# A change to a kernel

A Trainium2 kernel in raw Bass. Each change is traced through the code before it is run; then its result is given, and at the end why.

## The inputs

From the reference program:

~~~python
D_MODEL = 1024
BATCH = 1
SEQ = 1024
DEPTH = 1
DEC_BATCH = 8
DEC_SEQ = 4
PAST_LEN = 256
PAGE_SIZE = 128
HEAD_DIM = 64
N_HEADS = D_MODEL // HEAD_DIM
H_A = N_HEADS // 2
H_B = N_HEADS - H_A
KVH_B = 2
GROUP_B = H_B // KVH_B
IDX_HEADS = 8
IDX_DIM = 64
PATTERNS = ((128, 1), (512, 4), (2048, 16))
MAX_WINDOW = 2048
BAND = 128
TOPK_MAX = 256
QBLOCK = 128
ROPE_THETA = 500000.0
ROPE_DIM = HEAD_DIM // 4
D_FF = -(-8 * D_MODEL // (3 * 256)) * 256
EPS = 1e-6
PROJ_SIZES = (H_A * HEAD_DIM, H_A * HEAD_DIM, H_A * HEAD_DIM,
              H_B * HEAD_DIM, KVH_B * HEAD_DIM, KVH_B * HEAD_DIM,
              IDX_HEADS * IDX_DIM, IDX_DIM, IDX_HEADS)
PROJ_WIDTH = sum(PROJ_SIZES)
kernel_name = "hybrid_dilated_dsa_decoder_step"
_drawn_inputs = setup_inputs
def setup_inputs(seed: int = 0) -> dict:
    key = jax.random.key(seed)
    ks = jax.random.split(key, 24)
    f32 = jnp.float32
    n_pages = PAST_LEN // PAGE_SIZE
    n_pool = (5 * DEC_BATCH * n_pages + 3) // 4
    win_buf = min(MAX_WINDOW, PAST_LEN)
    nrm = lambda k, shape, scale=1.0: jax.random.normal(k, shape, f32) * scale
    gain = lambda k, shape: 1.0 + 0.02 * jax.random.normal(k, shape, f32)
    perm = jax.random.permutation(ks[8], n_pool)
    page_table = perm[:DEC_BATCH * n_pages].reshape(DEC_BATCH, n_pages).astype(jnp.int32)
    return {
        "x_prompt": nrm(ks[0], (BATCH, SEQ, D_MODEL)),
        "x_sample": nrm(ks[1], (DEC_BATCH, DEC_SEQ, D_MODEL)),
        "state_win_k": nrm(ks[2], (DEPTH, DEC_BATCH, win_buf, H_A, HEAD_DIM)),
        "state_win_v": nrm(ks[3], (DEPTH, DEC_BATCH, win_buf, H_A, HEAD_DIM)),
        "cache_k": nrm(ks[4], (DEPTH, n_pool, PAGE_SIZE, KVH_B, HEAD_DIM)),
        "cache_v": nrm(ks[5], (DEPTH, n_pool, PAGE_SIZE, KVH_B, HEAD_DIM)),
        "cache_idx_k": nrm(ks[6], (DEPTH, n_pool, PAGE_SIZE, IDX_DIM)),
        "page_table": page_table,
        "c_prompt": nrm(ks[7], (BATCH, D_MODEL)),
        "c_sample": nrm(ks[9], (DEC_BATCH, D_MODEL)),
        "w_ada": nrm(ks[10], (DEPTH, D_MODEL, 6 * D_MODEL), 0.5 * D_MODEL ** -0.5),
        "b_ada": nrm(ks[11], (DEPTH, 6 * D_MODEL), 0.02),
        "norm1_g": gain(ks[12], (DEPTH, D_MODEL)),
        "w_in": nrm(ks[13], (DEPTH, D_MODEL, PROJ_WIDTH), D_MODEL ** -0.5),
        "q_norm_a": gain(ks[14], (DEPTH, HEAD_DIM)),
        "k_norm_a": gain(ks[15], (DEPTH, HEAD_DIM)),
        "q_norm_b": gain(ks[16], (DEPTH, HEAD_DIM)),
        "k_norm_b": gain(ks[17], (DEPTH, HEAD_DIM)),
        "w_out": nrm(ks[18], (DEPTH, D_MODEL, D_MODEL), D_MODEL ** -0.5),
        "norm2_g": gain(ks[19], (DEPTH, D_MODEL)),
        "w_gate_up": nrm(ks[20], (DEPTH, D_MODEL, 2 * D_FF), D_MODEL ** -0.5),
        "w_down": nrm(ks[21], (DEPTH, D_FF, D_MODEL), D_FF ** -0.5),
    }
def setup_inputs(seed=0):
    import zlib
    import numpy as np
    out = dict(_drawn_inputs(seed))
    spreads = {}
    factors = {'norm1_g': 2.882,
     'q_norm_a': 8.0,
     'k_norm_a': 3.037,
     'q_norm_b': 8.0,
     'k_norm_b': 2.856,
     'norm2_g': 8.0}
    for name, (base, spread) in spreads.items():
        noise = np.random.default_rng([zlib.crc32(name.encode()), seed]).standard_normal(out[name].shape)
        drawn = base * np.exp(spread * noise) if base else spread * noise
        out[name] = __import__('jax').numpy.asarray(drawn.astype(out[name].dtype))
    for name, factor in factors.items():
        out[name] = (out[name] * factor).astype(out[name].dtype)
    return out
~~~

## The kernel

This version passes the check below. Parts that the changes do not touch are left out, as marked.

~~~python
from contextlib import ExitStack
import numpy as np
import concourse.bass as bass
from concourse import mybir
F32 = mybir.dt.float32
F32R = mybir.dt.float32r
BF16 = mybir.dt.bfloat16
U32 = mybir.dt.uint32
U8 = mybir.dt.uint8
I32 = mybir.dt.int32
ALU = mybir.AluOpType
ACT = mybir.ActivationFunctionType
AX = mybir.AxisListType
P = 128
# ... lines 15 to 19 left out
NSAMP = NSEQ * TSEQ
TOK = SEQ + NSAMP
THIRD = TOK // 3
NTILE = SEQ // P
HD = 64
PAST = 256
NEWW = PAST + NSAMP
DFF = 2816
NF = DFF // P
EPS = 1e-6
NEG = -1e30
TOPK = 256
TOPK_S = (PAST + TSEQ) // 4
WCH = 256
IDXT = list(range(2, NTILE))
# ... lines 35 to 37 left out
def constants():
# ... lines 39 to 43 left out
    def count(d):
        n = ((d >= 0) & (d <= 128)).astype(np.float64)
        n += (d >= 0) & (d % 4 == 0) & (d <= 512)
        n += (d >= 0) & (d % 16 == 0) & (d <= 2048)
        return n
# ... lines 49 to 73 left out
    kk = np.full((P, 7), float(TOPK), np.float32)
# ... lines 75 to 96 left out
    def at(self, name, shape, dt, off):
        size = int(np.prod(shape[1:])) * {F32: 4, F32R: 4, BF16: 2, U32: 4, U8: 1, I32: 4}[dt]
        self.end = off + (size + 31) // 32 * 32
        assert self.end <= self.size, (name, self.end)
        return self.nc.alloc_sbuf_tensor_at(name, list(shape), dt, offset=self.base + off)
def build(nc, A):
    T = Tensors(nc)
    ctx = ExitStack()
    with ctx:
        def sem(name):
            return ctx.enter_context(nc.semaphore(name))
# ... lines 108 to 117 left out
        assert pers <= PERS_END, pers
# ... lines 119 to 125 left out
def front(nc, A, S):
    T, sem, bank, wide = S["T"], S["sem"], S["bank"], S["wide"]
# ... lines 128 to 134 left out
    tk = T.at("tk", [P, 3, 7], F32, T.end)
    cnt = T.at("cnt", [P, 7], F32, T.end)
    flag = T.at("flag", [P, 7], F32, T.end)
# ... lines 138 to 143 stand in the diff
    rs = T.at("rs", [P, 4, 4], F32, T.end)
    iw = T.at("iw", [P, NTILE + 1, 8], F32, T.end)
    headsel = T.at("headsel", [P, 8], F32, T.end)
# ... lines 147 to 155 left out
    valid = T.at("valid", [NSAMP, NEWW], F32, T.end)
    modn = T.at("modn", [P, 2, WCH], F32, T.end)
    assert T.end <= 25344, T.end
# ... lines 159 to 169 left out
    LB = T.end
# ... lines 171 to 180 left out
    iqn = T.at("iqn", [P, NTILE + 1, 512], F32, LB)
# ... lines 182 to 184 left out
    width = [(i + 1) * P for i in IDXT] + [NEWW]
    ioff = [sum(width[:a]) for a in range(7)]
    sco = T.at("sco", [P, sum(width)], F32, T.end)
    relu = T.at("relu", [P, 2, 1024], F32, WB)
    kk = T.at("kk", [P, NTILE, 2, HD], F32R, T.end)
    ll = T.at("ll", [P, NTILE, 2, HD], F32R, T.end)
# ... lines 191 to 193 left out
    assert T.end <= UB
    ikF = T.at("ikF", [P, TOK], F32, UB)
    assert T.end <= LB
    ikTs = T.at("ikTs", [HD, 2, NEWW], F32, UB)
    rlS = T.at("rlS", [P, 2, NEWW], F32, T.end)
    assert T.end <= LB, T.end
    sig = T.at("sig", [P, sum(width)], F32, LB)
    junk = T.at("junk", [P, sum(width)], U8, LB + 18432)
# ... lines 202 to 207 stand in the diff
            ("va", VA + 256, 256), ("qb", QB, 256), ("qb", QB + 256, 256), ("kv", KB, 256)]
    ada_at = 2 * D // WCH
    adas = [("ada", a * WCH, WCH) for a in range(6 * D // WCH)]
    order = adas[:ada_at] + CH
    rest = adas[ada_at:]
    for c in LATE:
        order.append(c)
        order += rest[:2]
        rest = rest[2:]
    assert not rest
# ... lines 218 to 222 left out
    NIDX = 3 * (NTILE + 1)
# ... lines 224 to 273 left out
    for u in range(NIDX, len(units)):
# ... lines 275 to 282 left out
    small_t = sem("small_t")
    small_e = sem("small_e")
    x_tr = sem("x_tr")
# ... lines 286 to 292 stand in the diff
    ada_mm = sem("ada_mm")
    ada_nat = sem("ada_nat")
    ada_tr = sem("ada_tr")
# ... lines 296 to 305 left out
    wlo_done = sem("wlo_done")
    unit_mm = sem("unit_mm")
    unit_read = sem("unit_read")
# ... lines 309 to 318 stand in the diff
    tr_out = sem("tr_out")
    tr_out_v = sem("tr_out_v")
    def by_act(x):
# ... lines 322 to 330 left out
    ikf_out = sem("ikf_out")
    sx_tr = sem("sx_tr")
# ... lines 333 to 339 stand in the diff
        (causal[:], A["causal"]), (rope[:], A["rope"]), (tk[:], A["topk"]), (modsel[:], A["modsel"]),
        (headsel[:], A["headsel"]), (valid[:], A["valid_s"]), (expand[:], A["expand"]), (pick[:], A["pick"]),
# ... lines 342 to 349 left out
    with nc.Block() as block:
        @block.sync
        def _(sp):
            def load_x(t):
                rows = P if t < NTILE else NSAMP
                if t >= 3:
                    sp.wait_ge(x_tr, 2 * (t - 2))
                    sp.wait_ge(x_ss, t - 2)
# ... lines 358 to 417 left out
        def _(pe):
# ... lines 419 to 469 left out
            def project(n, turns=()):
# ... lines 471 to 483 left out
                for t in range(NTILE + 1):
# ... lines 485 to 493 left out
                    elif u >= NIDX:
                        pe.wait_ge(unit_read, NIDX)
# ... lines 496 to 509 left out
                    mm.then_inc(unit_mm, 1)
                    if t < len(turns):
                        ada_turn(turns[t])
# ... lines 513 to 520 stand in the diff
                        mm = pe.transpose(bank[2 + x % 2][:, j * P:(j + 1) * P],
                                          src[:, 4 * (x % 2) + j].rearrange("p a d -> p (a d)").bitcast(F32),
                                          ident[:])
# ... lines 524 to 558 left out
            def sample_indexer():
# ... lines 560 to 563 left out
                              start=True, stop=True)
                for h in range(8):
                    pe.transpose(bank[2][0:HD, h * 32:h * 32 + 32], iqn[0:NSAMP, NTILE, h * HD:(h + 1) * HD],
# ... lines 567 to 584 stand in the diff
                pe.wait_ge(sx_relu, 2)
                for g in range(2):
                    mm = pe.matmul(bank[2][0:NSAMP, 0:NEWW], wsel[:, g, :], rlS[:, g, :],
                                   start=(g == 0), stop=(g == 1))
                mm.then_inc(sx_sc, 1)
            for step in START:
                if step[0] == "x":
                    turn_x(int(step[1:]))
                elif step == "small":
                    small()
                elif step == "rs":
                    spread_factors()
                else:
                    a = int(step[3:])
# ... lines 599 to 618 left out
        def _(act):
            def turned(t):
# ... lines 621 to 625 left out
                if t:
                    act.wait_ge(x_ss, t)
                act.activation(xsq[0:rows, :], xnat[0:rows, t % 3, :], ACT.Square,
                               accum_out=xss[0:rows, 0, t:t + 1]).then_inc(x_ss, 1)
# ... lines 630 to 634 left out
            def ada_bias(a):
                act.wait_ge(ada_tr, a + 1)
                for j in range(2):
                    last = act.activation(modT[:, 2 * a + j, :], ada_bank[a][1][:, 9 * j:9 * j + 9], ACT.Identity,
                                          bias=vecT[:, 2 * a + j:2 * a + j + 1])
                last.then_inc(ada_done, 1)
# ... lines 641 to 649 left out
            def root(u):
                if u >= 0 and normed(u):
                    act.wait_ge(unit_read, u + 1)
                    act.activation(sd[:, u % 4, 0:heads(u)], ss[:, u % 4, 0:heads(u)], ACT.Sqrt,
                                   scale=1.0 / HD, bias=EPS).then_inc(sd_ready, 1)
            def unit(u):
# ... lines 656 to 661 left out
                elif kd == "ik":
# ... lines 663 to 665 left out
                    act.activation(iw[0:rows, t, :], src[0:rows, P - 8:P], ACT.Copy,
                                   scale=float(8 ** -0.5 * HD ** -0.5)).then_inc(unit_read, 1)
                else:
                    if u - NIDX >= 4:
                        act.wait_ge(unit_st[u % 4], 16 * nst[u - 4])
                    last = act.activation(ubuf[:, u % 4, :], src[:, 0:256], ACT.Copy)
                    if normed(u):
                        for h in range(heads(u)):
                            cols = slice(h * HD, (h + 1) * HD)
                            last = act.activation(usq[:, u % 4, cols], src[:, cols], ACT.Square,
                                                  accum_out=ss[:, u % 4, h:h + 1])
                    last.then_inc(unit_read, 1)
            for step in START:
                if step[0] == "x":
                    turned(int(step[1:]))
                elif step == "small":
                    act.wait_ge(consts_in, NCONST)
                    act.activation(crow[:], crow[:], ACT.Silu).then_inc(c_silu, 1)
                elif step == "rs":
# ... lines 685 to 691 stand in the diff
            split_w(base)
            split_w(base + 1)
            act.wait_ge(scaled_x, 1)
            for th in range(3):
# ... lines 696 to 699 left out
                for k in range(KD):
                    act.wait_ge(xn_ready, th * KD + k + 1)
                    act.activation(xhi[:, k, cols], xnorm[:, k, cols], ACT.Identity, scale=sc1[:, k, 0:1],
                                   bias=modT[:, k, 0:1]).then_inc(xhi_done, 1)
# ... lines 704 to 715 left out
            act.wait_ge(unit_rope, rope_before[NIDX])
            act.wait_ge(unit_mm, NIDX)
            act.activation(kk[:], ikn[:, 0:NTILE, :].unsqueeze(2).to_broadcast([P, NTILE, 2, HD]),
                           ACT.Copy).then_inc(ik_split, 1)
# ... lines 720 to 739 left out
            for h in range(8):
                if h + 1 < 8:
                    iq_high(h + 1)
                for a, i in enumerate(IDXT):
                    act.wait_ge(ix_mm, n + 1)
                    if n >= 2:
                        act.wait_ge(ix_acc, n - 1)
                    L = (i + 1) * P
                    act.activation(relu[:, n % 2, 0:L], wide[n % 2][:, 0:L], ACT.Relu).then_inc(ix_relu, 1)
# ... lines 749 to 754 stand in the diff
                act.wait_ge(sx_mm, 4 * (g + 1))
                act.activation(rlS[:, g, :], wide[g][:, 0:NEWW], ACT.Relu).then_inc(sx_relu, 1)
            ns = [n for n in range(ada_at + 3, len(order))]
            act.wait_ge(sx_sc, 1)
            turns = []
            for n in ns:
                if n in ada_no:
                    ada_evac(ada_no[n])
                    turns.append(ada_no[n])
                else:
                    c = proj_no[n]
                    for t in range(NTILE + 1):
                        u = c * (NTILE + 1) + t
                        unit(u)
# ... lines 769 to 774 stand in the diff
            for a in turns:
                ada_bias(a)
        @block.gpsimd
        def _(pool):
# ... lines 779 to 783 left out
            def split_w(n):
# ... lines 785 to 787 left out
                pool.tensor_tensor(wlo[:, c % 2, :, 0:w], raw[:, n % 3, :, 0:w],
                                   whi[:, c % 2, :, 0:w].bitcast(F32), ALU.subtract).then_inc(wlo_done, 1)
            chain = [0]
            def link(ins):
                chain[0] += 1
                ins.then_inc(pl, 1)
            def rotate(u):
# ... lines 795 to 819 left out
                link(pool.tensor_tensor(a_, x[:, :, 0:16], cs, ALU.mult))
                link(pool.tensor_tensor(b_[:, :, 0:8], x[:, :, 8:16], s1, ALU.mult))
                link(pool.tensor_tensor(b_[:, :, 8:16], x[:, :, 0:8], s2, ALU.mult))
                pool.wait_ge(pl, chain[0])
                pool.tensor_tensor(x[:, :, 0:16], a_, b_, ALU.add).then_inc(unit_rope, 1)
# ... lines 825 to 828 left out
                rotate(u)
            split_w(base + 2)
            for u in range(9, NIDX):
# ... lines 832 to 838 stand in the diff
            def load_pages(s):
                for j in range(2):
                    page = pool.value_load(pages[0:1, 2 * s + j:2 * s + j + 1], min_val=0, max_val=n_pool - 1)
# ... lines 842 to 844 left out
            for h in range(8):
                pool.wait_ge(iq_hi, h + 1)
                pool.tensor_tensor(qst[:, h % 2, :, 1, :], iqn[:, 2:NTILE, h * HD:(h + 1) * HD],
                                   qst[:, h % 2, :, 0, :].bitcast(F32), ALU.subtract).then_inc(iq_lo, 1)
# ... lines 849 to 863 left out
        def _(v):
            chain = [0]
            def link(ins):
                chain[0] += 1
                ins.then_inc(dve, 1)
            def joined():
                v.wait_ge(dve, chain[0])
# ... lines 871 to 876 left out
            def ada_bias(a):
                v.wait_ge(small_e, 1)
                v.wait_ge(ada_tr, a + 1)
                v.tensor_tensor(modT[:, 2 * a:2 * a + 2, :], ada_bank[a][1][:, 0:18].rearrange("p (j n) -> p j n", j=2),
                                vecT[:, 2 * a:2 * a + 2].unsqueeze(2).to_broadcast([P, 2, 9]),
# ... lines 882 to 888 stand in the diff
                    rows = P if t < NTILE else NSAMP
                    if t >= 3:
                        v.wait_ge(rstd_mm, t - 2)
                    v.tensor_scalar(xdiag[0:rows, t % 3, :], ident[0:rows, :], xss[0:rows, 0, t:t + 1], None,
                                    ALU.mult).then_inc(x_diag, 1)
# ... lines 894 to 897 left out
            def scaled(th):
                cols = slice(th * THIRD, (th + 1) * THIRD)
                v.wait_ge(rstd_done, th + 1)
                for k in range(KD):
                    v.tensor_tensor(xnorm[:, k, cols], xT[:, k, cols], rstd[:, cols], ALU.mult).then_inc(xn_ready, 1)
            for step in START:
                if step[0] == "x":
                    turned(int(step[1:]))
                elif step == "small":
# ... lines 907 to 921 left out
            v.scalar_tensor_tensor(out=sc1[:], in0=modT[:, 8:16, :], scalar=1.0,
                                   in1=vecT[:, 48:56].unsqueeze(2).to_broadcast([P, KD, 9]),
                                   op0=ALU.add, op1=ALU.mult).then_inc(scaled_x, 1)
# ... lines 925 to 927 left out
            v.tensor_tensor(xs, xs, sc1[:, :, 1:9].unsqueeze(3).to_broadcast([P, KD, NSEQ, TSEQ]),
                            ALU.mult).then_inc(scaled_x, 1)
            v.wait_ge(scaled_x, 2)
            v.tensor_tensor(xs, xs, modT[:, 0:8, 1:9].unsqueeze(3).to_broadcast([P, KD, NSEQ, TSEQ]),
                            ALU.add).then_inc(scaled_x, 1)
            for th in range(3):
                cols = slice(th * THIRD, min((th + 1) * THIRD, SEQ))
                if th == 2:
                    v.wait_ge(scaled_x, 3)
                    v.wait_ge(xhi_done, 2 * KD + 1)
                    v.tensor_tensor(xlo[:, :, SEQ:TOK], xnorm[:, :, SEQ:TOK], xhi[:, :, SEQ:TOK].bitcast(F32),
                                    ALU.subtract).then_inc(xlo_done, 1)
                for k in range(KD + 1):
                    if k < KD:
                        v.wait_ge(xhi_done, th * KD + k + 1 + (th == 2))
                        v.tensor_scalar(xnorm[:, k, cols], xnorm[:, k, cols], sc1[:, k, 0:1], modT[:, k, 0:1],
                                        ALU.mult, ALU.add).then_inc(xn_mod, 1)
                    if k:
                        v.wait_ge(xn_mod, th * KD + k)
                        v.tensor_tensor(xlo[:, k - 1, cols], xnorm[:, k - 1, cols],
                                        xhi[:, k - 1, cols].bitcast(F32), ALU.subtract).then_inc(xlo_done, 1)
            n = 0
            v.wait_ge(unit_read, NIDX)
# ... lines 951 to 965 left out
            for h in range(8):
                for a, i in enumerate(IDXT):
# ... lines 968 to 970 left out
                    if h == 0:
                        v.tensor_scalar(dst, relu[:, n % 2, 0:L], iw[:, i, h:h + 1], None,
                                        ALU.mult).then_inc(ix_acc, 1)
                    else:
                        v.wait_ge(ix_acc, n - 5)
                        v.scalar_tensor_tensor(out=dst, in0=relu[:, n % 2, 0:L], scalar=iw[:, i, h:h + 1], in1=dst,
                                               op0=ALU.mult, op1=ALU.add).then_inc(ix_acc, 1)
# ... lines 978 to 983 left out
            v.tensor_copy(ikTs[:, 0, PAST:NEWW], bank[2][0:HD, 256:288])
            v.tensor_copy(ikTs[:, 1, PAST:NEWW], bank[2][0:HD, 256:288]).then_inc(sx_ev, 1)
            link(v.tensor_tensor(whead[:], bank[3][:, 0:16].rearrange("p (g h) -> p g h", g=2),
                                 headsel[:].unsqueeze(1).to_broadcast([P, 2, 8]), ALU.mult))
            joined()
            link(v.tensor_reduce(wrow[:], whead[:], AX.X, ALU.add))
            joined()
# ... lines 991 to 997 stand in the diff
                    v.wait_ge(sx_mm, s - 1)
                v.tensor_copy(ikTs[:, s % 2, 0:PAST], bank[2 + s % 2][0:HD, 0:PAST]).then_inc(sx_ev, 1)
            v.wait_ge(sx_sc, 1)
            v.tensor_tensor(sco[0:NSAMP, ioff[6]:ioff[6] + NEWW], bank[2][0:NSAMP, 0:NEWW], valid[:],
                            ALU.add).then_inc(ix_acc, 1)
            def tiles():
                for a in range(7):
                    rows = NSAMP if a == 6 else P
                    yield a, rows, ioff[a], width[a]
            steps = []
            def causal_scores():
                v.wait_ge(ix_acc, 49)
                for a in range(6):
                    d0 = ioff[a] + width[a] - P
                    link(v.tensor_tensor(sco[:, d0:d0 + P], sco[:, d0:d0 + P], causal[:], ALU.add))
# ... lines 1013 to 1019 stand in the diff
                                         accum_out=cnt[0:r, a:a + 1]))
            def orient():
                joined()
                link(v.tensor_tensor(flag[:], cnt[:], tk[:, 0, :], ALU.is_ge))
                joined()
                link(v.tensor_scalar(sgn[:], flag[:], 2.0, -1.0, ALU.mult, ALU.add))
# ... lines 1026 to 1031 stand in the diff
                for a, r, o, w in tiles():
                    for rep in range(2):
                        if a < 6:
                            d = sig[:, o + w - P:o + w]
                            link(v.tensor_tensor(d, d, causal[:], ALU.add))
                        else:
# ... lines 1038 to 1061 stand in the diff
                                     accum_out=cnt[0:r, a:a + 1]))
                link(v.tensor_scalar(selE[0:r, 0:w], sco[0:r, o:o + w], flag[0:r, a:a + 1], None, ALU.is_equal))
                joined()
                link(v.tensor_tensor(kp[0:r, a:a + 1], tk[0:r, 0, a:a + 1], cnt[0:r, a:a + 1], ALU.subtract))
                link(v.tensor_tensor_scan(sig[0:r, o:o + w], selE[0:r, 0:w], selE[0:r, 0:w], 0.0,
                                          ALU.add, ALU.bypass))
                joined()
                link(v.scalar_tensor_tensor(out=sig[0:r, o:o + w], in0=sig[0:r, o:o + w], scalar=kp[0:r, a:a + 1],
                                            in1=selE[0:r, 0:w], op0=ALU.is_le, op1=ALU.mult))
                joined()
                link(v.scalar_tensor_tensor(out=sig[0:r, o:o + w], in0=selG[0:r, 0:w], scalar=-1.0,
                                            in1=sig[0:r, o:o + w], op0=ALU.add, op1=ALU.add))
                joined()
# ... lines 1075 to 1085 stand in the diff
            def scale(u):
                if u >= NIDX and normed(u):
# ... lines 1088 to 1092 left out
                    v.tensor_tensor(x, x, rs[:, u % 4, 0:nh].unsqueeze(2).to_broadcast([P, nh, HD]),
                                    ALU.mult).then_inc(unit_norm, 1)
            for n in range(ada_at + 3, len(order)):
                if n in proj_no:
                    for t in range(NTILE + 1):
                        u = proj_no[n] * (NTILE + 1) + t
                        search(u - NIDX)
                        scale(u - 1)
            scale(len(units) - 1)
            assert not steps
            joined()
def attention(nc, A, S):
    T, sem, bank, wide = S["T"], S["sem"], S["bank"], S["wide"]
# ... lines 1106 to 1207 left out
    fbank, after, group_after = [], [], {}
# ... lines 1209 to 1244 left out
    with nc.Block() as block:
# ... lines 1246 to 1291 left out
        def _(pool):
# ... lines 1293 to 1296 left out
            def lows(h):
                pool.wait_ge(q_hi, h + 1)
                pool.tensor_tensor(qst[:, :, 1, :], qn[:, (h // 2) % 2, :, HD * (h % 2):HD * (h % 2) + HD],
                                   qst[:, :, 0, :].bitcast(F32), ALU.subtract).then_inc(q_lo, 1)
                r, cols = ksrc(h)
                if kbuild(h):
                    pool.wait_ge(k_hi, kb_before[h] + 1)
                    pool.tensor_tensor(lst[:], kn[r][:, :, cols].unsqueeze(2).to_broadcast([P, NTILE, 2, HD]),
                                       kst[:].bitcast(F32), ALU.subtract).then_inc(k_lo, 1)
            def low_v(h):
                r, cols = ksrc(h)
                if vbuild(h):
                    hi, lo = halves(h)
                    pool.wait_ge(v_hi, vb_before[h] + 1)
                    pool.tensor_tensor(vS[:, h % 2, :, lo], vn[r][:, :, cols],
                                       vS[:, h % 2, :, hi].bitcast(F32), ALU.subtract).then_inc(v_lo, 1)
# ... lines 1313 to 1329 left out
        def _(pe):
# ... lines 1331 to 1336 left out
            def fill(x):
# ... lines 1338 to 1340 left out
                if kind == "p":
                    i = a % NTILE
                    last = min(4 * b + 4, i + 1)
# ... lines 1344 to 1356 left out
            def scores(n):
                h, i = divmod(n, NTILE)
                if i == 0:
                    last = head_fills[h][-1] + 1
                    pe.wait_ge(act_out, act_before[last])
                    pe.wait_ge(dve_out, dve_before[last])
# ... lines 1363 to 1371 left out
            def values(h, g, j):
                nj = 4 * g + 4
                if j == 0:
                    last = step_fills[NTILE * h + 4 * g + 3][-1] + 1
                    pe.wait_ge(act_out, act_before[last])
                    pe.wait_ge(dve_out, dve_before[last])
# ... lines 1378 to 1403 left out
        def _(act):
# ... lines 1405 to 1452 left out
            for n in range(LAST):
                h, i = divmod(n, NTILE)
                if 1 <= n <= NSTEP:
# ... lines 1456 to 1460 left out
                    act.activation(prob[:, m % RING, 0:L], smx[:, m % 2, 0:L], ACT.Exp, scale=-1.0,
                                   bias=nmax[:, m % 4:m % 4 + 1],
                                   accum_out=rowsum[:, m // NTILE, m % NTILE:m % NTILE + 1]).then_inc(s_exp, 1)
# ... lines 1464 to 1477 left out
        def _(v):
            def evac(x):
# ... lines 1480 to 1483 left out
                if kind == "p":
# ... lines 1485 to 1490 left out
                    v.tensor_tensor(pL[g][:, 4 * b:4 * b + nb, i % 4, :],
                                    src[:, 0:nb * P].rearrange("p (j n) -> p j n", n=P),
                                    pH[g][:, 4 * b:4 * b + nb, i % 4, :].bitcast(F32),
                                    ALU.subtract).then_inc(dve_out, 1)
# ... lines 1495 to 1503 left out
            v.tensor_tensor(qst[:, :, 1, :], qn[:, 0, :, 0:HD], qst[:, :, 0, :].bitcast(F32),
                            ALU.subtract).then_inc(q_lo, 1)
            v.wait_ge(k_hi, 1)
            v.tensor_tensor(lst[:], kn[0][:, :, 0:HD].unsqueeze(2).to_broadcast([P, NTILE, 2, HD]),
                            kst[:].bitcast(F32), ALU.subtract).then_inc(k_lo, 1)
# ... lines 1509 to 1512 left out
            for n in range(LAST):
                h, i = divmod(n, NTILE)
                if n < NSTEP:
# ... lines 1516 to 1520 left out
                    v.tensor_tensor_reduce(smx[:, n % 2, 0:L], wide[n % 2][:, 0:L], mask, -(HD ** -0.5), 3e38,
                                           ALU.add, ALU.min, nmax[:, n % 4:n % 4 + 1]).then_inc(s_max, 1)
                for x in at_step[n]:
                    evac(x)
                for h, g, j in value_work[n]:
                    if j == 4 * g + 3:
                        hi, _ = halves(h)
                        v.wait_ge(o_low, 2 * h + g + 1)
                        v.tensor_tensor(oT[hi, h // 2, 512 * g:512 * g + 512], bank[g][hi, :], osum[hi, g, :],
                                        ALU.add).then_inc(o_out, 1)
def sample_attention(nc, A, S):
    T, sem, bank, wide = S["T"], S["sem"], S["bank"], S["wide"]
# ... lines 1533 to 1582 left out
    with nc.Block() as block:
# ... lines 1584 to 1619 left out
        def _(pe):
# ... lines 1621 to 1641 left out
            for g in range(2):
                pe.matmul(bank[2 + g][:, 0:NEWW], expand[:, g, :], mask_sb[:], start=True, stop=True).then_inc(mm_m, 1)
# ... lines 1644 to 1713 left out
        def _(act):
# ... lines 1715 to 1720 left out
            for x in range(4):
                act.wait_ge(mx, x + 1)
                act.activation(pr[:, x, :], smx[:, x, :], ACT.Exp, scale=-1.0, bias=nmax[:, x:x + 1],
                               accum_out=lsum[:, x:x + 1]).then_inc(ex, 1)
        @block.vector
        def _(v):
            v.reciprocal(rinv[:], rowsum[:]).then_inc(inv, 1)
            def scale_rows(u):
                p, g = divmod(u, 2)
                v.wait_ge(spread, u + 1)
                v.tensor_tensor(oT[:, p, 512 * g:512 * g + 512], oT[:, p, 512 * g:512 * g + 512], bank[0][:],
                                ALU.mult).then_inc(scaled, 1)
# ... lines 1733 to 1738 left out
            for h in range(8):
                c, half = h % 4, h // 4
                last = v.tensor_copy(qb[HD * half:HD * half + HD, :, h, :],
                                     bank[0][HD * half:HD * half + HD, 128 + c * 32:160 + c * 32]
                                     .rearrange("p (n t) -> p n t", t=TSEQ))
            last.then_inc(qe, 1)
            v.wait_ge(kt, 2)
            for r in range(4):
                v.tensor_copy(kTa[:, r, :, PAST:NEWW], bank[1][:, 0:128].rearrange("p (c n) -> p c n", c=4))
                last = v.tensor_copy(kTb[:, r, PAST:NEWW], bank[1][:, 128:160])
            last.then_inc(ke, 1)
            for g in range(2):
                v.wait_ge(mm_m, g + 1)
                v.tensor_copy(mask[:, 2 + g, :], bank[2 + g][:, 0:NEWW]).then_inc(me, 1)
# ... lines 1753 to 1764 left out
            for x in range(4):
                v.wait_ge(sc, 1 + x % 2)
                g, c0 = x % 2, 512 * (x // 2)
                v.tensor_tensor_reduce(smx[:, x, :], wide[g][:, c0:c0 + NEWW], mask[:, x, :], -(HD ** -0.5), 3e38,
                                       ALU.add, ALU.min, nmax[:, x:x + 1]).then_inc(mx, 1)
            for x in range(4):
# ... lines 1771 to 1773 left out
                v.tensor_scalar(pr[:, x, :], pr[:, x, :], rsum[:, x:x + 1], None, ALU.mult).then_inc(nr, 1)
# ... lines 1775 to 1779 left out
            for x in range(4):
                g = x % 2
                v.wait_ge(om, x + 1)
                if x < 2:
                    src = wide[g][:, 0:512].rearrange("p (h d) -> p h d", d=HD)
                    v.tensor_tensor(ob[:, x, :].rearrange("p (h d) -> p h d", d=HD), src,
                                    headsel[:].unsqueeze(2).to_broadcast([P, 8, HD]), ALU.mult).then_inc(oe, 1)
                else:
                    src = wide[g][:, 512:640].rearrange("p (a d) -> p a d", a=2).unsqueeze(2).to_broadcast([P, 2, 4, HD])
                    v.tensor_tensor(ob[:, x, :].rearrange("p (a h d) -> p a h d", a=2, h=4), src,
                                    headsel[:].rearrange("p (a h) -> p a h", a=2).unsqueeze(3)
                                    .to_broadcast([P, 2, 4, HD]), ALU.mult).then_inc(oe, 1)
            v.wait_ge(xt, 1)
            v.tensor_copy(oT[:, :, SEQ:TOK], bank[3][:, 0:256].rearrange("p (k n) -> p k n", k=8))
def back(nc, A, S):
    T, sem, bank, wide = S["T"], S["sem"], S["bank"], S["wide"]
# ... lines 1796 to 1868 left out
    with nc.Block() as block:
# ... lines 1870 to 2003 left out
        def _(act):
# ... lines 2005 to 2046 left out
            for th in range(3):
                act.wait_ge(ssq, 3 * (KD - 1) + th + 1)
                act.activation(rstd[:, third(th)], pb[4 + th][:, 0:THIRD], ACT.Sqrt, scale=1.0 / D,
                               bias=EPS).then_inc(rs_a, 1)
            for th in range(3):
# ... lines 2052 to 2055 left out
                for k in range(KD):
                    act.wait_ge(xn_a, th * KD + k + 1)
                    act.activation(ahi[:, k, cols], xn[:, k, cols], ACT.Identity,
                                   bias=modT[:, 24 + k, 0:1]).then_inc(xn_hi, 1)
# ... lines 2060 to 2081 left out
        def _(pool):
            def split_out(d):
                pool.wait_ge(ow_hi, d + 1)
                pool.tensor_tensor(owl[:, d % 2], ow[:, d % 2], owh[:, d % 2].bitcast(F32), ALU.subtract).then_inc(ow_lo, 1)
            def split_gate_up(i, r):
                pool.wait_ge(gw_hi, 2 * i + r + 1)
                pool.tensor_tensor(gwl[r][:], gw[r][:], gwh[r][:].bitcast(F32), ALU.subtract).then_inc(gw_lo, 1)
            def split_down(i, r):
                pool.wait_ge(dw_hi, 2 * i + r + 1)
                pool.tensor_tensor(dwl[:, r, :], dw[:, r, :], dwh[:, r, :].bitcast(F32), ALU.subtract).then_inc(dw_lo, 1)
            def pair(i, last):
                for r in range(2):
                    for th in range(3):
                        pool.wait_ge(h_hi, 6 * i + 3 * r + th + 1)
                        pool.tensor_tensor(hlo[:, r, third(th)], hf[:, (3 * r + th) % 2, :],
                                           hhi[:, r, third(th)].bitcast(F32), ALU.subtract).then_inc(h_lo, 1)
# ... lines 2098 to 2111 left out
        def _(v):
            v.memset(ysum[:], 0.0)
            v.scalar_tensor_tensor(out=sc2[:], in0=modT[:, 32:40, :], scalar=1.0,
                                   in1=vecT[:, 56:64].unsqueeze(2).to_broadcast([P, KD, 9]),
                                   op0=ALU.add, op1=ALU.mult).then_inc(op_link, 1)
            for th in range(3):
                for k in range(KD):
                    v.wait_ge(o_hi, KD * th + k + 1)
                    v.tensor_tensor(alo[:, k, third(th)], oT[:, k, third(th)], ahi[:, k, third(th)].bitcast(F32),
                                    ALU.subtract).then_inc(o_lo, 1)
            for d in range(KD):
# ... lines 2123 to 2125 left out
                for th in range(3):
# ... lines 2127 to 2131 left out
                    ins = v.scalar_tensor_tensor(out=x1[:, d, cols], in0=src[:, 0:n], scalar=modT[:, 16 + d, 0:1],
                                                 in1=x1[:, d, cols], op0=ALU.mult, op1=ALU.add)
                    if th == 2:
# ... lines 2135 to 2139 left out
                        ins = v.tensor_tensor(x1[:, d, SEQ:TOK], x1[:, d, SEQ:TOK], otmp[:, d % 2, :], ALU.add)
# ... lines 2141 to 2181 left out
            def down(i, first, between=lambda th: None):
                for th in range(3):
# ... lines 2184 to 2186 left out
                    for d in range(KD):
# ... lines 2188 to 2192 left out
                        ins = v.scalar_tensor_tensor(out=x1[:, d, cols], in0=src[:, 0:n],
                                                     scalar=modT[:, 40 + d, 0:1], in1=x1[:, d, cols],
                                                     op0=ALU.mult, op1=ALU.add)
                        if th == 2:
                            ins = v.tensor_tensor(ysum[:, d, :], ysum[:, d, :], src[:, n:THIRD], ALU.add)
# ... lines 2198 to 2261 left out
~~~

## The check

Each version is built for the chip and then run in the instruction-level simulator with its race detector on. The run must end, and the outputs must be finite and agree with the reference within bounds. A version can fail by a data race, a semaphore race, a deadlock, NaN or inf, wrong values, a read of memory that it has not written, or a refusal by the build. The simulator fills memory that was never written with NaN and refuses most reads of bytes that still belong to an earlier tile.

## Change 1, to the kernel above

~~~diff
--- before.py
+++ after.py
@@ -138,6 +138,8 @@
     sgn = T.at("sgn", [P, 7], F32, T.end)
     kp = T.at("kp", [P, 7], F32, T.end)
     nok = T.at("nok", [P, 7], U32, T.end)
+    kc = T.at("kc", [P, 7], F32, T.end)
+    up = T.at("up", [P, 2], F32, T.end)
     cand = T.at("cand", [P, 7], U32, T.end)
     ss = T.at("ss", [P, 4, 4], F32, T.end)
     sd = T.at("sd", [P, 4, 4], F32, T.end)
@@ -202,6 +204,15 @@
     selG = T.at("selG", [P, 1024], F32, LB + 18432)
     selE = T.at("selE", [P, 1024], F32, T.end)
     assert T.end <= LB + 18432 + 8192
+    tally = T.at("tally", [P, 896 + 1024], BF16, T.end)
+    BITS = 31
+    NSLOT = 9 * (NTILE + 1) - 5
+    NSTEPS = 2 + 2 * BITS + 2 + 7
+    def slot_of(step):
+        return next(s for s in range(NSLOT) if -(-NSTEPS * (s + 1) // NSLOT) > step)
+    tallies_after = {}
+    for q in range(BITS):
+        tallies_after.setdefault(slot_of(1 + 2 * q) + 1, []).append(q)
     n_pool = A["cache_idx_k"].shape[1]
     CH = [("iq", IQ, 256), ("iq", IQ + 256, 256), ("ik", PROJ - P, P)]
     LATE = [("qa", QA, 256), ("qa", QA + 256, 256), ("ka", KA, 256), ("ka", KA + 256, 256), ("va", VA, 256),
@@ -286,7 +297,6 @@
     x_lowT = sem("x_lowT")
     x_highT = sem("x_highT")
     x_ss = sem("x_ss")
-    x_root = sem("x_root")
     x_diag = sem("x_diag")
     rstd_mm = sem("rstd_mm")
     rstd_done = sem("rstd_done")
@@ -309,10 +319,11 @@
     sd_ready = sem("sd_ready")
     rs_done = sem("rs_done")
     unit_norm = sem("unit_norm")
+    cand_ready = sem("cand_ready")
+    wide_tally = sem("wide_tally")
     unit_rope = sem("unit_rope")
     unit_st = [sem(f"unit_st{r}") for r in range(4)]
     ik_split = sem("ik_split")
-    ik_splitl = sem("ik_splitl")
     iq_hi = sem("iq_hi")
     iq_lo = sem("iq_lo")
     tr_fill = sem("tr_fill")
@@ -333,7 +344,6 @@
     sx_ev = sem("sx_ev")
     sx_mm = sem("sx_mm")
     sx_relu = sem("sx_relu")
-    sx_we = sem("sx_we")
     sx_sc = sem("sx_sc")
     ik_out = sem("ik_out")
     const_loads = [
@@ -513,8 +523,8 @@
             def indexer():
                 pe.wait_ge(ada_done, ada_at)
                 for x in range(4):
-                    src, ready = ((kk, ik_split), (ll, ik_splitl))[x // 2]
-                    pe.wait_ge(ready, 1)
+                    src, ready = ((kk, 1), (ll, 2))[x // 2]
+                    pe.wait_ge(ik_split, ready)
                     if x >= 2:
                         wait_out(pe, x - 2)
                     for j in range(4):
@@ -567,18 +577,17 @@
                                  ident[0:NSAMP, 0:NSAMP])
                 pe.transpose(bank[2][0:HD, 256:288], ikn[0:NSAMP, NTILE, :],
                              ident[0:NSAMP, 0:NSAMP]).then_inc(sx_tr, 1)
-                pe.wait_ge(sx_we, 1)
-                pe.wait_ge(sx_ev, 1)
+                pe.wait_ge(sx_ev, 2)
                 pe.wait_ge(ix_relu, 48)
                 pe.wait_ge(pg_in, 32 * NSEQ)
                 for s in range(NSEQ):
                     b = bank[2 + s % 2]
                     if s >= 2:
-                        pe.wait_ge(sx_ev, s)
+                        pe.wait_ge(sx_ev, s + 1)
                     for j in range(2):
                         mm = pe.transpose(b[0:HD, j * P:(j + 1) * P], pg[:, s, j, :], ident[:])
                     mm.then_inc(sx_tr, 1)
-                    pe.wait_ge(sx_ev, s + 2)
+                    pe.wait_ge(sx_ev, s + 3)
                     r = 32 * (s % 4)
                     pe.matmul(wide[s // 4][r:r + 32, 0:NEWW], iqTs[:, s].rearrange("d h t -> d (h t)"),
                               ikTs[:, s % 2, :], start=True, stop=True).then_inc(sx_mm, 1)
@@ -685,7 +694,7 @@
                     act.wait_ge(x_ss, NTILE + 1)
                     for rows, c0, c1 in ((P, 0, NTILE), (NSAMP, NTILE, NTILE + 1)):
                         act.activation(xss[0:rows, 1, c0:c1], xss[0:rows, 0, c0:c1], ACT.Sqrt, scale=1.0 / D,
-                                       bias=EPS).then_inc(x_root, 1)
+                                       bias=EPS).then_inc(x_ss, 1)
                 else:
                     ada_evac(int(step[3:]))
             base = ada_at
@@ -749,6 +758,12 @@
                     n += 1
                     if a == 3 and h + 1 < 8:
                         copy_out(7 + 2 * h)
+            def tally_wide(q):
+                act.wait_ge(cand_ready, q + 1)
+                for a in (4, 5):
+                    last = act.activation(tally[:, ioff[a] - ioff[4]:ioff[a] - ioff[4] + width[a]], sig[:, ioff[a]:ioff[a] + width[a]], ACT.Sign,
+                                          bias=cand[:, a:a + 1].bitcast(F32), accum_out=cnt[:, a:a + 1])
+                last.then_inc(wide_tally, 1)
             pj = [n for n in range(ada_at + 3, len(order)) if n not in ada_no]
             split_w(pj[0])
             for g in range(2):
@@ -769,6 +784,8 @@
                         root(u - 1)
                         if turns:
                             ada_bias(turns.pop(0))
+                        for q in tallies_after.get(u - NIDX, ()):
+                            tally_wide(q)
                         if t == SPLIT_AT and pj.index(n) + 1 < len(pj):
                             split_w(pj[pj.index(n) + 1])
             root(len(units) - 1)
@@ -832,7 +849,7 @@
                 rotate(u)
             pool.wait_ge(ik_split, 1)
             pool.tensor_tensor(ll[:], ikn[:, 0:NTILE, :].unsqueeze(2).to_broadcast([P, NTILE, 2, HD]),
-                               kk[:].bitcast(F32), ALU.subtract).then_inc(ik_splitl, 1)
+                               kk[:].bitcast(F32), ALU.subtract).then_inc(ik_split, 1)
             pool.wait_ge(unit_rope, rope_before[NIDX])
             pool.dma_start(A["ik_p"][0, 0].rearrange("(t p) d -> p t d", p=P), ikn[:, 0:NTILE, :]).then_inc(ik_out, 16)
             pool.dma_start(A["ik_s"][0].rearrange("n t d -> (n t) d"), ikn[0:NSAMP, NTILE, :]).then_inc(ik_out, 16)
@@ -882,7 +899,7 @@
                                 ALU.add).then_inc(ada_done, 1)
             def factors():
                 for g, (rows, c0, c1) in enumerate(((P, 0, NTILE), (NSAMP, NTILE, NTILE + 1))):
-                    v.wait_ge(x_root, g + 1)
+                    v.wait_ge(x_ss, NTILE + 2 + g)
                     link(v.reciprocal(xss[0:rows, 0, c0:c1], xss[0:rows, 1, c0:c1]))
                 joined()
                 for t in range(NTILE + 1):
@@ -991,7 +1008,7 @@
             for g in range(2):
                 link(v.tensor_scalar(wsel[:, g, :], pick[:, g, :], wrow[:, g:g + 1], None, ALU.mult))
             v.wait_ge(dve, chain[0])
-            v.memset(cnt[:], 0.0).then_inc(sx_we, 1)
+            v.memset(cnt[:], 0.0).then_inc(sx_ev, 1)
             for s in range(NSEQ):
                 v.wait_ge(sx_tr, s + 2)
                 if s >= 2:
@@ -1013,7 +1030,9 @@
                 link(v.tensor_scalar(mask_b[:, moff[0]:moff[0] + P], causal[:], 1.0, None, ALU.mult))
                 link(v.memset(mask_b[:, moff[1]:moff[1] + P], 0.0))
                 link(v.tensor_scalar(mask_b[:, moff[1] + P:moff[1] + 2 * P], causal[:], 1.0, None, ALU.mult))
-                link(v.memset(cand[:], 1 << 30))
+                link(v.memset(cand[:, 0:4], 1 << 30))
+                link(v.memset(cand[:, 4:6], 3 << 30))
+                link(v.memset(cand[:, 6:7], 1 << 30))
                 joined()
                 for a, r, o, w in tiles():
                     link(v.tensor_scalar(junk[0:r, o:o + w], sco[0:r, o:o + w], 0.0, 0.0, ALU.is_ge, ALU.add,
@@ -1026,6 +1045,11 @@
                 link(v.tensor_tensor(kp[:], flag[:], tk[:, 1, :], ALU.mult))
                 joined()
                 link(v.tensor_tensor(kp[:], kp[:], tk[:, 2, :], ALU.add))
+                joined()
+                link(v.tensor_scalar(kc[:], kp[:], 1.0, None, ALU.mult))
+                joined()
+                for a in (4, 5):
+                    link(v.tensor_scalar(kc[:, a:a + 1], kp[:, a:a + 1], 2.0, float(-width[a]), ALU.mult, ALU.add))
                 for a, r, o, w in tiles():
                     link(v.tensor_scalar(sig[0:r, o:o + w], sco[0:r, o:o + w], sgn[0:r, a:a + 1], None, ALU.mult))
                 joined()
@@ -1038,24 +1062,49 @@
                             d = sig[0:r, o:o + w]
                             link(v.tensor_tensor(d, d, valid[:], ALU.add))
                         joined()
-            def count(b, group):
-                if group == 0:
-                    joined()
+                v.memset(up[:], 0.0).then_inc(cand_ready, 1)
+            def count():
+                joined()
                 for a, r, o, w in tiles():
-                    if a in ((4, 5) if group == 0 else (0, 1, 2, 3, 6)):
+                    if a not in (4, 5):
                         link(v.tensor_scalar(junk[0:r, o:o + w], sig[0:r, o:o + w], cand[0:r, a:a + 1].bitcast(F32),
                                              0.0, ALU.is_ge, ALU.add, accum_out=cnt[0:r, a:a + 1]))
             def decide(b):
+                v.wait_ge(wide_tally, BITS - b)
                 joined()
-                link(v.tensor_tensor(nok[:], cnt[:], kp[:], ALU.is_lt))
+                link(v.tensor_tensor(nok[:], cnt[:], kc[:], ALU.is_lt))
                 joined()
                 link(v.scalar_tensor_tensor(out=cand[:], in0=nok[:], scalar=b, in1=cand[:],
                                             op0=ALU.logical_shift_left, op1=ALU.bitwise_xor))
                 joined()
                 if b:
-                    link(v.tensor_scalar(cand[:], cand[:], 1 << (b - 1), None, ALU.bitwise_xor))
-                else:
-                    link(v.tensor_tensor(flag[:], cand[:].bitcast(F32), sgn[:], ALU.mult))
+                    v.tensor_scalar(cand[:], cand[:], 1 << (b - 1), None, ALU.bitwise_xor).then_inc(cand_ready, 1)
+                    v.wait_ge(cand_ready, BITS + 1 - b)
+            def next_up():
+                c = cand[:, 4:6].bitcast(F32)
+                link(v.scalar_tensor_tensor(out=up[:], in0=c, scalar=0.75 * 2.0 ** -23, in1=c,
+                                            op0=ALU.mult, op1=ALU.add))
+                joined()
+                link(v.tensor_scalar(flag[:, 4:6], up[:], -1.0, None, ALU.mult))
+                joined()
+                for a in (4, 5):
+                    o, w = ioff[a], width[a]
+                    link(v.tensor_scalar(junk[:, o:o + w], sig[:, o:o + w], flag[:, a:a + 1], 0.0, ALU.is_ge, ALU.add,
+                                         accum_out=cnt[:, a:a + 1]))
+            def thresholds():
+                c = cand[:].bitcast(F32)
+                joined()
+                link(v.tensor_tensor(kc[:, 4:6], cnt[:, 4:6], kp[:, 4:6], ALU.is_ge))
+                link(v.tensor_tensor(up[:], up[:], c[:, 4:6], ALU.subtract))
+                joined()
+                link(v.tensor_tensor(up[:], up[:], kc[:, 4:6], ALU.mult))
+                joined()
+                link(v.tensor_tensor(up[:], up[:], c[:, 4:6], ALU.add))
+                joined()
+                link(v.tensor_tensor(flag[:], c, sgn[:], ALU.mult))
+                link(v.tensor_scalar(up[:], up[:], -1.0, None, ALU.mult))
+                joined()
+                link(v.tensor_tensor(flag[:, 4:6], up[:], sgn[:, 4:6], ALU.mult))
             def select(a, r, o, w):
                 joined()
                 link(v.tensor_scalar(selG[0:r, 0:w], sco[0:r, o:o + w], flag[0:r, a:a + 1], 0.0, ALU.is_gt, ALU.add,
@@ -1075,11 +1124,13 @@
                 dst = mask_sb[:] if a == 6 else mask_b[:, moff[IDXT[a]]:moff[IDXT[a]] + w]
                 link(v.tensor_scalar(dst, sig[0:r, o:o + w], -NEG, None, ALU.mult))
             steps += [causal_scores, orient]
-            for b in range(30, -1, -1):
-                steps += [lambda b=b: count(b, 0), lambda b=b: count(b, 1), lambda b=b: decide(b)]
+            for b in range(BITS - 1, -1, -1):
+                steps += [count, lambda b=b: decide(b)]
+            steps += [next_up, thresholds]
             for args in tiles():
                 steps.append(lambda args=args: select(*args))
-            n_steps, n_slots = len(steps), 9 * (NTILE + 1) - 5
+            n_steps, n_slots = len(steps), NSLOT
+            assert n_steps == NSTEPS
             def search(slot):
                 while steps and n_steps - len(steps) < -(-n_steps * (slot + 1) // n_slots):
                     steps.pop(0)()
~~~

### Trace

1. The hunks, in order.
- Adds `kc` [P,7] and `up` [P,2] in the small SBUF area.
- Adds `tally` [P,1920] BF16 after `selE`, plus `BITS`, `NSLOT`, `NSTEPS`, `slot_of` and `tallies_after`.
- Drops `x_root`, `ik_splitl` and `sx_we`; adds `cand_ready` and `wide_tally`.
- The PE indexer waits `ik_split` at 1 or 2; the sample indexer waits `sx_ev` one higher.
- The ACT square root increments `x_ss`; new `tally_wide(q)` is called in the unit loop.
- Pool's `ll` split increments `ik_split`.
- Vector: `factors` waits `x_ss`; the `cnt` memset increments `sx_ev`; `cand` columns 4:6 start at `3 << 30`; `kc` is built; `count`, `decide`, `next_up`, `thresholds` and the step list are rewritten.

2. Space. `kc` takes 32 bytes and `up` 32, so 64 more under `assert T.end <= 25344`. The total cannot be formed, since lines 147 to 155 are left out.
`sig` holds 384+512+640+768+896+1024+288 = 4512 columns, 18048 bytes, below LB+18432. `selG` and `selE` end exactly at LB+26624. `tally` adds 3840 bytes, ending at LB+30464.
Does it meet `sco`, which is live? `iqn` ends at LB+18432, and lines 182 to 184, which decide where `sco` begins, are left out. `sco` has to clear `selG`/`selE`, so it is not inside the first 26624 bytes, but the next 3840 are unseen. This stays open as a residual risk, not a finding.

3. `x_ss`. ACT makes nine increments, waits for `NTILE + 1` = 9, and then the two square roots give 10 and 11. Vector waits `NTILE + 2 + g` = 10, 11. All increments are on ACT, whose queue the Trainium skill's PSUM page calls strict FIFO. Earlier waits at `t - 2` need only the squares. This closes.

4. `ik_split`. ACT's `kk` copy gives 1. Pool does `pool.wait_ge(ik_split, 1)` before the `ll` subtract, which gives 2. A wait of 1 can be met only by ACT and 2 only after both, though two engines increment. PE's `(ll, 2)` is right.

5. `sx_ev`. The second `ikTs` copy gives 1 and the `cnt` memset gives 2. The memset follows `v.wait_ge(dve, chain[0])`, so `wsel` is complete at 2. Sample s then gives s+3. PE at s=0 waits 2, then 3. At s=2 it waits 3 (bank 2 evacuated by s=0), then 5. At s=7 it waits 8 (s=5 gave 8), then 10. Every value matches.

6. Step and slot counts. There are nine late projection chunks of nine units, so 81 slots; `NSLOT` = 76. The list holds 2+62+2+7 = 73 = `NSTEPS`, so the assert holds. A slot runs at most one step, as 73/76 < 1. `cand_ready` q+1 comes from step 1 for q=0 (end of `orient`), and from decide q-1, at index 3+2(q-1) = 1+2q, otherwise. That is what `slot_of(1 + 2 * q)` names.
First trip: step 1 is in slot 1, so ACT tallies at unit 2. Middle: q=15, step 31, s+1 > 32.27, slot 32, tally at 33. Last: q=30, step 61, s+1 > 63.5, slot 63, tally at 64 < 81. All 31 tallies are issued.

7. Can Vector and ACT block each other? Decide q is step 3+2q, at least two slots after step 1+2q, so it sits in a slot later than ACT's tally unit sa. Before it, Vector has scaled up to unit sa-1. ACT before that tally does `unit(sa)`, which needs the store of sa-4, and `root(sa-1)`.
Conversely, ACT's tally waits on `search(sa-1)`, before which Vector did `scale` only up to sa-3, whose root ACT did at unit sa-2. PE needs `unit_read` and weight splits from earlier ACT work; `split_w` for the next chunk follows the tally but is needed only by the next chunk. No cycle appears in the printed lines.

8. Values of the two semaphores. `memset(up)` makes `cand_ready` 1. Decide b=30 waits `wide_tally` 1, toggles bit 29, gives 2 and waits `BITS + 1 - b` = 2. At b=1 it waits `wide_tally` 30 and `cand_ready` 31. At b=0 it waits `wide_tally` 31 and makes no increment. Correct.

9. Shared memory. ACT reads `sig`; its writes were each followed by `joined()` before `memset(up)`. ACT reads `cand`, which Vector changes only after the `wide_tally` wait. ACT writes `cnt` columns 4 and 5 while Vector's `count` skips them; the next tally follows `cand_ready`, issued after decide's joins. The `cnt` memset precedes the tally through `sx_ev` 2, PE, `sx_sc` and `act.wait_ge(sx_sc, 1)`. `tally` slices 0:896 and 896:1920 are disjoint; repeats are separated by the round trip. `select` rewrites `sig` only after tally 30 was awaited.

10. Is the Sign sum equivalent? `3 << 30` is 0xC0000000, or -2.0, so Sign sees sig-|c|. Toggling bits 29 to 0 and clearing bit 30 leave the sign bit alone. `3 << 30` exceeds a signed 32-bit value but fits U32 and is exact in fp32. The sum is 2·gt + eq - w, compared with `kc` = 2·kp - w. Masked entries near -1e30 give -1, as in lt. Without a tie the test equals count >= kp.
With sig == c at the threshold, gt + 1/2 < kp, so that candidate is refused and the search ends one float lower. Does anything restore it?

11. `next_up` computes c·(1 + 0.75·2^-23). For mantissa m in [1,2) the increment is 0.75m ulp, from 0.75 to just under 1.5, which rounds to one ulp, also across a binade. It then counts sig >= -up exactly and `thresholds` takes `up` only where the count is >= kp. With c = -0, `up` is zero and either choice is zero. `up - c` and its re-addition are exact, so the equality test in `select` sees the true kth value.

12. Links in the new Vector code. `kp` is joined before `kc` is copied, and the copy is joined before columns 4 and 5 are overwritten; later joins cover those. In `next_up`, `up` and `flag` are joined before use. `thresholds` joins first; `flag[:]` is joined before `flag[:, 4:6]`. `select` begins with `joined()` and uses `kp`, not `kc`. The `selG` alias of `junk` is behind that join.

13. Operands. ACT gets F32 `sig`, a [P,1] F32 bitcast bias, BF16 output and an F32 accumulator, all SBUF. Values ±1 and 0 are exact in BF16, and the sum is in fp32. The accumulator form matches the Square calls' shape and overwrites. The Trainium skill does not list Sign among its named functions, but the tables carry sign with a 1-ulp budget.

14. Weighing. No printed line yields a failure. The riskiest new access is ACT's `accum_out=cnt[:, a:a + 1]` against Vector's `decide`, closed by `v.wait_ge(wide_tally, BITS - b)` and, the other way, `act.wait_ge(cand_ready, q + 1)`. What remains is the unseen place of `sco` beside `tally` and the 64 bytes against 25344. The forecast is that the version passes.

Verdict before the run: it passes the check (chance of passing: 82 in 100).

### Result

The version read memory that it had not written, or went out of bounds.

~~~text
RuntimeError: Attempt to read data for sbuf tensor sco_106 (id: 63) accessed memory that's potentially conflicting with
  - tally_120 (line 101, 
~~~

## Trying a fix

The message, cut after "line 101,", names a read of `sco_106` whose bytes conflict with `tally_120`. Step 2 left this overlap open. `selE` ends at LB+26624, and `tally = T.at("tally", [P, 896 + 1024], BF16, T.end)`, added after the bound's assert, takes the next 3840 bytes. `sco` likely begins in them; it is live until `select`, so the first `tally_wide` overwrites scores. A repair must supply 3840 bytes inside the old bound, idle during the search. `sig` ends at LB+18048, so `junk` moved there ends at LB+22560 and `tally` at LB+26400. Both overlay only `selG`, `selE` and the dead tail of `iqn`. Keeping `junk` at LB+18432 would leave 3680 bytes, 160 too few.

~~~diff
--- before.py
+++ after.py
@@ -201,9 +201,10 @@
     assert T.end <= LB, T.end
     sig = T.at("sig", [P, sum(width)], F32, LB)
-    junk = T.at("junk", [P, sum(width)], U8, LB + 18432)
+    junk = T.at("junk", [P, sum(width)], U8, T.end)
+    tally = T.at("tally", [P, 896 + 1024], BF16, T.end)
+    assert T.end <= LB + 18432 + 8192
     selG = T.at("selG", [P, 1024], F32, LB + 18432)
     selE = T.at("selE", [P, 1024], F32, T.end)
     assert T.end <= LB + 18432 + 8192
-    tally = T.at("tally", [P, 896 + 1024], BF16, T.end)
     BITS = 31
     NSLOT = 9 * (NTILE + 1) - 5
~~~

`tally` now ends 224 bytes below the old bound and stays clear of `sco`. The last tally is awaited through `wide_tally` before `select` writes `selG` or `selE`. `junk` reaches 384 bytes of `iqn`'s sample tile, whose PE reads precede `sx_tr`, which Vector awaits. ACT's first tally follows `sx_sc` and `cand_ready`, so whatever the indexer kept there should be dead. The remaining risk is a fault in the new search that the overwritten scores hid. Chance of passing: 80 in 100.

The patched version passed the check.

The run confirms the move of `junk` and `tally`, tested together; it was not run on a chip. It cures the overlap and gives up no part of the change. "Both overlay only `selG`, `selE`" goes too far: lines 182 to 184 may place tiles there too. "A repair must supply 3840 bytes inside the old bound" is too strict: no printed line reads `tally`, so its two slices could share 2048 bytes with the second write ordered after the first. The start of `sco` was guessed.

## Why change 1 failed

Two tensors may share bytes only when the value that one keeps in them is dead before the other overwrites it. The check's description points to that rule: the simulator refuses most reads of bytes that still belong to an earlier tile.

Before the change, `assert T.end <= LB + 18432 + 8192` kept the scratch of the search below that limit, with no byte to spare. The change put `tally` just above it, and the message reports a read of `sco` that conflicts with `tally`. The scores stay live until the last `select`, so on the chip BF16 signs would be expected to replace some of them and give wrong masks (not run).

The trace in hindsight. Step 2 went wrong. It computed "ending at LB+30464", granted that `sco` "is live", and then left the overlap as "a residual risk, not a finding".

It never weighed `assert T.end <= LB + 18432 + 8192`, which `selE` meets with zero bytes to spare. That limit suggests live bytes above it, and `tally` was placed past it with no assert of its own. The exact start of `sco` is not printed, but the ceiling was strong evidence.

Step 14's "No printed line yields a failure" gave that evidence no weight and put `cnt` first as the riskiest access. Recounted, the semaphore values, the slots 1, 32 and 63, the 73 steps and the Sign arithmetic hold. The patched version keeps them.

To carry over. When a change appends a buffer at `T.end` just after an assert that caps a reused region, add its bytes to that cap and treat an overrun as a finding if a tensor above is still read later. When the buffer is moved inside the region, recount the scratch that runs at the same time on another engine.
